# A change to a kernel

A Trainium2 kernel in raw Bass. Each change is traced through the code before it is run; then its result is given, and at the end why.

## The inputs

From the reference program:

~~~python
D_MODEL = 1024
BATCH = 1
SEQ = 256
DEPTH = 1
HEAD_DIM = 64
FOX_HEADS = 8
NSA_HEADS = 8
NSA_GROUPS = 2
NSA_HPG = NSA_HEADS // NSA_GROUPS
BRANCH_WIDTH = 512
N_BRANCH = 2
N_NSA_BRANCH = 3
ROPE_DIM = HEAD_DIM // 4
ROPE_THETA = 500000.0
Q_BLOCK = 128
CMP_LEN = 32
CMP_STRIDE = 16
CMP_HIDDEN = 2 * HEAD_DIM
SLC_LEN = 64
SLC_TOP = 16
WINDOW = 512
FORGET_BIAS_INIT = 4.0
FORCED_SCORE = 1e9
NEG_INF = -1e30
PEER_HEADS = 8
N_KEYS = 128
N_EXPERTS = N_KEYS * N_KEYS
PEER_QDIM = 256
PEER_TOPK = 16
PEER_CHUNK = 128
RMS_EPS = 1e-6
KV_WIDTH = NSA_GROUPS * HEAD_DIM
IN_SPLITS = (BRANCH_WIDTH, BRANCH_WIDTH, BRANCH_WIDTH, FOX_HEADS, BRANCH_WIDTH,
             KV_WIDTH, KV_WIDTH, KV_WIDTH, KV_WIDTH, KV_WIDTH, KV_WIDTH,
             NSA_HEADS * N_NSA_BRANCH, N_BRANCH * D_MODEL)
D_IN = sum(IN_SPLITS)
DELTA_HEAD_DIM = 128
DELTA_WIDTH = D_MODEL // 2
N_DELTA_HEADS = DELTA_WIDTH // DELTA_HEAD_DIM
SHORT_CONV = 5
CHUNK = 64
POOL_WINDOWS = (2, 4, 8, 16)
def setup_inputs(seed=0):
    out = dict(first_inputs(seed))
    for name, value in second_inputs(seed + 1).items():
        if name != "x":
            out[name + "_2"] = value
    return out
def setup_inputs(seed=0):
    import zlib
    import numpy as np
    out = dict(_drawn_inputs(seed))
    spreads = {}
    factors = {'norm_mix': 4.918,
     'fox_f_bias': 16.986,
     'nsa_cmp_pos': 7.747,
     'norm_ffn': 17.191,
     'norm_mix_w_2': 3.113,
     'head_norm_w_2': 5.809,
     'pool_scale_2': 4.03,
     'norm_ffn_w_2': 4.252,
     'norm_final_w_2': 8.081}
    for name, (base, spread) in spreads.items():
        noise = np.random.default_rng([zlib.crc32(name.encode()), seed]).standard_normal(out[name].shape)
        drawn = base * np.exp(spread * noise) if base else spread * noise
        out[name] = __import__('jax').numpy.asarray(drawn.astype(out[name].dtype))
    for name, factor in factors.items():
        out[name] = (out[name] * factor).astype(out[name].dtype)
    return out
~~~

## The kernel

This version passes the check below. Parts that the changes do not touch are left out, as marked.

~~~python
import concourse.bass as bass
from concourse import mybir
from contextlib import ExitStack
F32 = mybir.dt.float32
F32R = mybir.dt.float32r
U32 = mybir.dt.uint32
ALU = mybir.AluOpType
ACT = mybir.ActivationFunctionType
AX = mybir.AxisListType
P = 128
D = 1024
KB = D // P
S = 256
NT = S // P
HW = 1024
PW = 2048
BANK = 512
# ... lines 18 to 20 left out
TOPK = 16
NKEYS = 128
NEXP, CAP = 16, 32
EPS = 1e-6
# ... lines 25 to 28 left out
    def __init__(self, eng, sem, n=0):
        self.eng, self.sem, self.n = eng, sem, n
# ... lines 31 to 58 left out
def build_kernel(nc, A, out):
    ctx = ExitStack()
    with ctx:
        def sb(stack, name, shape, dt=F32):
            return stack.enter_context(nc.sbuf_tensor(name, shape, dt))
        stage_sems = []
        def lasting_sem(name):
            return ctx.enter_context(nc.semaphore(name))
        def sem(name):
            stage_sems.append(nc.alloc_semaphore(name))
            return stage_sems[-1]
# ... lines 70 to 74 left out
        ident = sb(ctx, "ident", [P, P])
# ... lines 76 to 78 left out
        ps = ctx.enter_context(nc.psum_tensor("ps", [P, 8, BANK], F32))
# ... lines 80 to 91 left out
        def link(eng, name, s):
            old = links.get(name)
            links[name] = Link(eng, s, old.n if old else 0)
            return links[name]
        class T:
            pass
        T.nc, T.A, T.ctx, T.sb, T.sem, T.link, T.ps = nc, A, ctx, sb, sem, link, ps
        T.chain_act, T.chain_dve = chain_act, chain_dve
        T.ident, T.h, T.gains, T.ss = ident, h, gains, ss
        T.out, T.arena = out, arena
        T.ring1_tile = ring1_tile
        T.ring1, T.ring2_sems, T.ring3_sems = ring1, ring2_sems, ring3_sems
        def stream1(g):
            return A["stream1"][g]
        T.stream1 = stream1
        def stream2(g):
            return A["stream2"][g]
        T.stream2 = stream2
        x_loaded = sem("x_loaded")
        with nc.Block() as block:
# ... lines 112 to 117 left out
            def _(act):
                act.dma_start(gains[:, :, :], A["gains"]).then_inc(consts_loaded, 16)
                act.dma_start(ident[:, :], A["ident"]).then_inc(consts_loaded, 16)
                act.wait_ge(consts_loaded, 32)
                act.wait_ge(x_loaded, 16)
        T.hT, T.conv_w, T.ab_w = hT, conv_w, ab_w
        T.ring2 = Ring([arena[:, i * PW:(i + 1) * PW] for i in range(RING2)], *ring2_sems)
        second = Carve(arena[:, RING2 * PW:])
        T.utok, T.pool_m, T.qkv = second(2, NT, 256), second(NT, 4, S), second(12, S)
        T.z = arena[:, 14 * PW:14 * PW + DHEADS * S].rearrange("p (h s) -> p h s", h=DHEADS)
        T.split_stack = ExitStack()
# ... lines 129 to 136 left out
    T.parts = r("h_parts", (2, KB, S))
    T.w_parts = r("w_parts", (2, 2, HW))
def front(T, name, gain, ring, g0, groups, small, refill, xs=None, late_gates=None):
    nc, ps, hT, h, ss = T.nc, T.ps, T.hT, T.h, T.ss
    sem = T.sem
    squares_done, mean_done, root_done, scaled = (sem(f"{name}_{s}") for s in ("squares", "mean", "root", "scaled"))
# ... lines 143 to 148 left out
    stack = ExitStack()
    if xs is None:
        xs = T.sb(stack, f"{name}_xs", [P, NT, D])
    def pieces_of(eng, body):
        done = 0
# ... lines 154 to 167 left out
    with nc.Block() as block:
# ... lines 169 to 172 left out
        def _(act):
# ... lines 174 to 176 left out
            nc.scalar.activation(ss[:, 2:4], ss[:, 2:4], ACT.Sqrt).then_inc(root_done, 1)
# ... lines 178 to 185 left out
            for b in range(TB):
                act.wait_ge(bank_ready, b + 1)
                for kk in range(2):
                    k = 2 * b + kk
                    nc.scalar.activation(hT[:, k, :], ps[:, b, kk * S:(kk + 1) * S], ACT.Copy,
                                         scale=T.gains[:, gain, k:k + 1]).then_inc(bank_free, 1)
# ... lines 192 to 214 left out
        def _(dve):
            link = T.link(dve, "dve", T.chain_dve)
            dve.wait_ge(squares_done, NT)
            nc.vector.tensor_scalar(ss[:, 2:4], ss[:, 0:2], 1.0 / D, EPS, ALU.mult, ALU.add).then_inc(mean_done, 1)
# ... lines 219 to 226 left out
            if n_split:
                split_low(0, 0)
                split_low(1, 0)
                for b in range(TB):
                    dve.wait_ge(h_high, b + 1)
                    two = slice(2 * b, 2 * b + 2)
# ... lines 233 to 298 left out
def mixer1(T):
    nc, A, ps, sem = T.nc, T.A, T.ps, T.sem
    stack = ExitStack()
    sb = lambda name, shape: T.sb(stack, name, shape)
    h, hT, ident, ring = T.h, T.hT, T.ident, T.ring1
# ... lines 304 to 326 left out
    def small(pe, done):
# ... lines 328 to 334 left out
        last.then_inc(done, 1)
    gate_high, gate_low, gate_done, gate_kept = [sem(f"merge_{n}") for n in ("high", "low", "done", "kept")]
# ... lines 337 to 377 left out
    def gate_keep(act, pair):
        act.wait_ge(gate_done, 2 * pair + 2)
        at = MERGE + 2 * pair
        nc.scalar.activation(proj[:, at:at + 2, :].rearrange("p b s -> p (b s)"), ps[:, 7, :], ACT.Copy).then_inc(gate_kept, 1)
    def gate_keep_late(dve, pair):
        dve.wait_ge(gate_done, 2 * pair + 2)
        at = MERGE + 2 * pair
        nc.vector.tensor_copy(proj[:, at:at + 2, :].rearrange("p b s -> p (b s)"), ps[:, 7, :]).then_inc(gate_kept, 1)
    with nc.Block() as block:
# ... lines 387 to 454 left out
        def _(act):
# ... lines 456 to 461 left out
            nc.scalar.activation(ft[:, 2, :], ft[:, 2, :], ACT.Ln, bias=1.0).then_inc(fe_ready, 1)
# ... lines 463 to 477 left out
        def _(dve):
            link = T.link(dve, "dve", T.chain_dve)
            nc.vector.memset(kb[:, :, :, NCMP:], 0.0).then_inc(kb_ready, 1)
            for j in range(2):
                tok = proj[:, KC + j, :].rearrange("p (a b) -> p a b", b=16)
                for lh in range(2):
                    nc.vector.tensor_tensor(
# ... lines 485 to 487 left out
                        ALU.add).then_inc(kb_ready, 1)
            nc.vector.tensor_scalar(ft[:, 0, :], ps[:, 4, 0:S], fbias[:, 0:1], None, ALU.add).then_inc(fz_ready, 1)
# ... lines 490 to 520 left out
FOX, CMP, SLC, WIN = range(4)
def attention(T, stack, proj, vtok, gates, clog, kcmp, vcmp, causal, mask_cmp, sel8,
              gate_split_high, gate_split_low, gate_unit, gate_keep, gate_keep_late):
    nc, A, ps, sem = T.nc, T.A, T.ps, T.sem
# ... lines 525 to 544 left out
    with nc.Block() as block:
# ... lines 546 to 554 left out
        def _(pe):
# ... lines 556 to 558 left out
            def score(n):
# ... lines 560 to 564 left out
                for hp in range(2):
                    pair = 2 * hg + hp
# ... lines 567 to 592 left out
            def values(n):
# ... lines 594 to 597 left out
                done = sum(1 for u in units[:n] if u[2] in (FOX, WIN))
                if first and done:
                    pe.wait_ge(out_sb, done)
# ... lines 601 to 614 left out
        def _(dve):
            link = T.link(dve, "dve", T.chain_dve)
            def mask_max(n):
# ... lines 618 to 627 left out
                nc.vector.tensor_tensor(quad(x), sc(n)[:, :, :, 0:w],
                                        m.unsqueeze(1).unsqueeze(1).broadcast_to([P, 2, 2, w]), ALU.add).then_inc(masked, 1)
# ... lines 630 to 632 left out
            def normalise(n):
# ... lines 634 to 645 left out
                nc.vector.tensor_tensor(x, x, stat[:, n % LB, 3, :].unsqueeze(2).broadcast_to([P, 4, w]), ALU.mult).then_inc(p_ready, 1)
# ... lines 647 to 689 left out
    T.yT, T.proj = yT, proj
def merge_and_peer(T):
    nc, A, ps, sem, ring = T.nc, T.A, T.ps, T.sem, T.ring1
    h, hT, ident = T.h, T.hT, T.ident
    arena, yT, proj = T.arena, T.yT, T.proj
    stack = ExitStack()
# ... lines 696 to 706 left out
    DIAGS, WQ = 8, 2 * HEADS
# ... lines 708 to 711 left out
    diag = carve(DIAGS, P)
# ... lines 713 to 715 left out
    ab, abf, i12 = carve(2, TOPK).bitcast(U32), carve(2, TOPK), carve(2, TOPK)
# ... lines 717 to 746 left out
    uses, turn, before = {}, [], []
# ... lines 748 to 759 left out
    dot_done, gelu_done, coef_ready, diag_ready, slot_free, peer_res = (sem(n) for n in (
# ... lines 761 to 774 left out
    f_high, f_low, f_done, f_kept = (sem(f"mix2_{n}") for n in ("high", "low", "done", "kept"))
# ... lines 776 to 781 left out
    with nc.Block() as block:
# ... lines 783 to 832 left out
        def _(pe):
# ... lines 834 to 912 left out
            def picks(j):
                for n in range(G * j, G * j + G):
                    t, first, last_pick = n // (PICKS // NT), n % (PICKS // NT) == 0, (n + 1) % (PICKS // NT) == 0
                    pe.wait_ge(diag_ready, n + 1)
# ... lines 917 to 996 left out
        def _(act):
# ... lines 998 to 1001 left out
            def squares(t, b):
                act.wait_ge(res_done, 2 * t + b + 1)
                cols = slice(b * BANK, (b + 1) * BANK)
                nc.scalar.activation(xs[:, t, cols], h[:, t, cols], ACT.Square,
                                     accum_out=ssq[:, 2 * t + b:2 * t + b + 1]).then_inc(squares_done, 1)
            def root(t):
                act.wait_ge(mean_done, t + 1)
                nc.scalar.activation(ssq[:, 8 + t:9 + t], ssq[:, 6 + t:7 + t], ACT.Sqrt).then_inc(root_done, 1)
            def evacuate(t):
                act.wait_ge(bank_ready, 2 * t + 1)
                for k in range(4):
                    nc.scalar.activation(hT[:, k, tok(t)], ps[:, 2 * t, k * P:(k + 1) * P], ACT.Copy,
                                         scale=T.gains[:, 1, k:k + 1]).then_inc(h_act, 1)
# ... lines 1015 to 1048 left out
            def second_root(t):
                act.wait_ge(fin_mean, t + 1)
                nc.scalar.activation(fss[:, t, 6:8], fss[:, t, 4:6], ACT.Sqrt).then_inc(fin_root, 1)
            def second_evacuate(t):
                act.wait_ge(fin_bank, 2 * t + 1)
                for k in range(4):
                    nc.scalar.activation(hT[:, k, tok(t)], ps[:, 4 * t, k * P:(k + 1) * P], ACT.Copy,
                                         scale=T.gains[:, 2, k:k + 1]).then_inc(fin_act, 1)
# ... lines 1057 to 1066 left out
            def coefficients(i):
# ... lines 1068 to 1072 left out
                for n in range(n0, n0 + size):
                    if n >= DIAGS:
                        act.wait_ge(slot_free, n - DIAGS + 1)
                    nc.scalar.activation(diag[:, n % DIAGS, :], ident[:, :], ACT.Copy,
                                         scale=coef[:, u % 2, n % TOPK:n % TOPK + 1]).then_inc(diag_ready, 1)
# ... lines 1078 to 1163 left out
            nc.scalar.activation(h[:, 1, :], gained[1], ACT.Copy, scale=fss[:, 1, 8:9]).then_inc(fin_row, 1)
# ... lines 1165 to 1172 left out
        def _(dve):
            link = T.link(dve, "dve", T.chain_dve)
            for c in range(4):
# ... lines 1176 to 1182 left out
                nc.vector.tensor_tensor(merged[:, 2 * c:2 * c + 2, :].rearrange("p b s -> p (b s)"),
                                        mt[:, c % 2, 0, :], mt[:, c % 2, 1, :], ALU.add).then_inc(merge_ready, 1)
            def residual(t, b):
# ... lines 1186 to 1190 left out
                nc.vector.tensor_tensor(x, x, ps[:, 4 + 2 * t + b, :], ALU.add).then_inc(res_done, 1)
            def mean(t):
# ... lines 1193 to 1195 left out
                nc.vector.scalar_tensor_tensor(ssq[:, 6 + t:7 + t], ssq[:, 2 * t + 1:2 * t + 2], 1.0 / D, ssq[:, 4 + t:5 + t],
                                               ALU.mult, ALU.add).then_inc(mean_done, 1)
            def scale(t):
# ... lines 1199 to 1237 left out
            def pairs(u):
# ... lines 1239 to 1243 left out
                flat = cand[:, :, :].rearrange("p i j -> p (i j)")
# ... lines 1245 to 1254 left out
            def experts_of(u):
# ... lines 1256 to 1260 left out
                nc.vector.scalar_tensor_tensor(idx[:, u % 3, :], i12[:, 0, :], float(NKEYS), i12[:, 1, :],
                                               ALU.mult, ALU.add).then_inc(idx_ready, 1)
            def dots(i):
                j, n0, size = groups[i]
                for n in range(n0, n0 + size):
                    u, k = n // TOPK, n % TOPK
                    dve.wait_ge(landed[place_of(n)], 16 * turn[n])
                    nc.vector.tensor_tensor_reduce(slot(n)[:, 0:D], slot(n)[:, 0:D], xrow(j // (QUADS // NT)), 1.0, 0.0,
                                                   ALU.mult, ALU.add, act_in[:, u % 2, k:k + 1]).then_inc(dot_done, 1)
# ... lines 1270 to 1278 left out
            def second_scale(t):
                dve.wait_ge(fin_root, t + 1)
                nc.vector.reciprocal(fss[:, t, 8:10], fss[:, t, 6:8]).then_inc(fin_inv, 1)
# ... lines 1282 to 1333 left out
            for j in range(1, QUADS):
                for n, i in enumerate(of_quad(j)):
# ... lines 1336 to 1343 left out
                    if n == 0 and j == QUADS // NT + 1:
                        dve.wait_ge(slot_free, FIRST)
                        nc.vector.tensor_tensor(h[:, 0, :], h[:, 0, :], ps[:, 4:6, :].rearrange("p b d -> p (b d)"), ALU.add).then_inc(fin_h, 1)
# ... lines 1347 to 1350 left out
                    if n == 0 and j == QUADS // NT + 4:
# ... lines 1352 to 1355 left out
                        nc.vector.scalar_tensor_tensor(fss[:, 0, 5:6], fss[:, 0, 4:5], EPS, fss[:, 0, 2:3], ALU.mult, ALU.add).then_inc(fin_mean, 1)
# ... lines 1357 to 1369 left out
            for b in range(2):
# ... lines 1371 to 1375 left out
                nc.vector.tensor_tensor(h[:, 1, cols], h[:, 1, cols], ps[:, 6 + b, :], ALU.add).then_inc(fin_h, 1)
# ... lines 1377 to 1386 left out
            link(nc.vector.scalar_tensor_tensor(fss[:, 1, 4:5], fss[:, 1, 1:2], 1.0 / D, fss[:, 1, 0:1], ALU.mult, ALU.add))
            link(nc.vector.scalar_tensor_tensor(fss[:, 1, 2:3], fss[:, 1, 4:5], EPS, fss[:, 1, 2:3], ALU.mult, ALU.add))
            nc.vector.scalar_tensor_tensor(fss[:, 1, 5:6], fss[:, 1, 3:4], 1.0 / D, fss[:, 1, 2:3], ALU.mult, ALU.add).then_inc(fin_mean, 1)
# ... lines 1390 to 1397 left out
class ExpertRing:
# ... lines 1399 to 1406 left out
    def arrived(self, eng, i, pair=0):
        eng.wait_ge(self.loaded[i % RING3], 16 * (i // RING3 + 1) + pair * (16 * PAIR // RING3))
DHEADS, DK, CH = 4, 128, 64
NU = NT * 2 * DHEADS
# ... lines 1411 to 1414 left out
def second_block(T):
    nc, A, ps, sem = T.nc, T.A, T.ps, T.sem
    h, hT, ident = T.h, T.hT, T.ident
    ring = T.ring2
    high = T.arena[:, RING2 * PW:]
    T.expert_ring = ExpertRing(T.arena, *T.ring3_sems)
    stack = ExitStack()
    sb = lambda name, *shape: T.sb(stack, name, [P, *shape])
    utok, pool_m, qkv, z = T.utok, T.pool_m, T.qkv, T.z
    more = Carve(high[:, 8192:])
    vT = more(DHEADS, S)
    more(NT, D)
    dp = more(4, S)
    more(DHEADS, S)
    oT = more(KB, S)
# ... lines 1430 to 1432 left out
    ones = sb("ones", P)
# ... lines 1434 to 1436 left out
    head_norm = sb("head_norm", 1)
    a_log = sb("a_log", 8)
    dt_bias = sb("dt_bias", 8)
    tok2 = sb("tok2", 2, NT, DHEADS, P)
    loads = [(pool_m, "pool_m"), (masks[:, :, :, :], "masks"), (inc[:, :, :], "inc"), (inc_own[:, :, :], "inc_own"),
             (decay_mask[:, :, :], "decay_mask"), (eye_own[:, :], "eye_own"), (same_chunk[:, :], "same_chunk"), (ones[:, :], "ones"),
             (pool_w[:, :, :], "pool_w"),
             (pool_scale[:, :], "pool_scale"), (head_norm[:, :], "head_norm"), (a_log[:, :], "a_log"),
             (dt_bias[:, :], "dt_bias")]
    c2 = sem("second_consts")
# ... lines 1447 to 1462 stand in the diff
        def _(sync):
            for dst, name in loads:
                sync.dma_start(dst, A[name]).then_inc(c2, 16)
        @block.scalar
        def _(act):
            link = T.link(act, "act", T.chain_act)
            for b in range(12):
                nc.scalar.activation(part(b // 4)[:, b % 4, :], qkv[:, b, :], ACT.Copy, scale=conv_w[:, b, 2:3]).then_inc(centre, 1)
            act.wait_ge(ab_ps, 1)
            ab = ps[:, 4, 0:32].rearrange("p (t d c h) -> p t d c h", t=NT, d=2, c=2)
            nc.scalar.activation(abr[:, 0, :, :, :], ab[:, :, :, 0, :], ACT.Copy).then_inc(a_in, 1)
            nc.scalar.activation(beta, ab[:, :, :, 1, :], ACT.Sigmoid).then_inc(ab_in, 1)
            for i in range(2):
                act.wait_ge(conv_done, i + 1)
                nc.scalar.activation(part(i), part(i), ACT.Silu).then_inc(silu_done, 1)
# ... lines 1478 to 1488 stand in the diff
            act.wait_ge(c2, 16 * len(loads))
            link(nc.scalar.activation(abr[:, 1, :, :, :], abr[:, 0, :, :, :], ACT.Abs))
            link(nc.scalar.activation(abr[:, 1, :, :, :], abr[:, 1, :, :, :], ACT.Exp, scale=-1.0))
            nc.scalar.activation(a_log[:, :], a_log[:, :], ACT.Exp).then_inc(al_exp, 1)
            nc.scalar.activation(abr[:, 1, :, :, :], abr[:, 1, :, :, :], ACT.Ln, bias=1.0).then_inc(g_exp, 1)
            for b in range(2):
                act.wait_ge(kv_ps, b + 1)
                nc.scalar.activation(tok2[:, 0, b, :, :], ps[:, 4 + b, :].rearrange("p (h d) -> p h d", h=DHEADS), ACT.Copy)
# ... lines 1497 to 1499 left out
            act.wait_ge(conv_done, 3)
            nc.scalar.activation(part(2), part(2), ACT.Silu).then_inc(v_silu, 1)
            act.wait_ge(pool2_ps, 1)
            for i in range(4):
                nc.scalar.activation(oT[:, 4 + i, :], ps[:, 2 + i // 2, (i % 2) * S:(i % 2 + 1) * S], ACT.Copy, scale=pool_scale[:, i:i + 1])
        @block.vector
        def _(dve):
            link = T.link(dve, "dve", T.chain_dve)
            def convolve(i, blocks, done):
                for tap in (0, 1, 3, 4):
                    off = tap - 2
                    lo, hi = max(0, -off), min(S, S - off)
                    for b in blocks:
                        y = part(i)[:, b % 4, lo:hi]
                        last = nc.vector.scalar_tensor_tensor(y, qkv[:, b, lo + off:hi + off], conv_w[:, b, tap:tap + 1], y,
                                                              ALU.mult, ALU.add)
                    if tap < 4 or not done:
# ... lines 1517 to 1524 stand in the diff
            dve.wait_ge(a_in, 1)
            dve.wait_ge(c2, 16 * len(loads))
            dtb = dt_bias[:, :].rearrange("p (d h) -> p d h", d=2).unsqueeze(1).broadcast_to([P, NT, 2, DHEADS])
            nc.vector.tensor_tensor(abr[:, 0, :, :, :], abr[:, 0, :, :, :], dtb, ALU.add).then_inc(g_in, 1)
            flat = qkT.rearrange("p c h s -> p (c h) s")
# ... lines 1530 to 1545 stand in the diff
            link(nc.vector.scalar_tensor_tensor(abr[:, 2, :, :, :], abr[:, 0, :, :, :], 0.0, abr[:, 1, :, :, :], ALU.max, ALU.add))
            dve.wait_ge(al_exp, 1)
            alb = a_log[:, :].rearrange("p (d h) -> p d h", d=2).unsqueeze(1).broadcast_to([P, NT, 2, DHEADS])
            nc.vector.scalar_tensor_tensor(g_, abr[:, 2, :, :, :], -1.0, alb, ALU.mult, ALU.mult)
            for b in range(2):
                dve.wait_ge(kv_ps, 3 + b)
                nc.vector.tensor_copy(tok2[:, 1, b, :, :], ps[:, 6 + b, :].rearrange("p (h d) -> p h d", h=DHEADS))
        @block.tensor
        def _(pe):
            for t in range(NT):
                for k in range(KB):
                    last = nc.tensor.matmul(ps[:, 4, t * 16:(t + 1) * 16], hT[:, k, t * P:(t + 1) * P], ab_w[:, k, :],
                                            start=(k == 0), stop=(k == KB - 1))
            last.then_inc(ab_ps, 1)
            def token_input(n, t):
                w = ring.piece(8 + n).rearrange("p (k c) -> p k c", k=KB)
                for k in range(KB):
                    last = nc.tensor.matmul(ps[:, 2 + n, t * S:(t + 1) * S], hT[:, k, t * P:(t + 1) * P], w[:, k, :],
# ... lines 1564 to 1584 stand in the diff
                                            pool_m[:, t, i, :], start=(t == 0), stop=(t == NT - 1))
                last.then_inc(pool_ps, 1)
            pe.wait_ge(ab_in, 1)
            pe.wait_ge(kv_ready, 4)
            for b in range(2):
                for hd in range(DHEADS):
                    last = nc.tensor.transpose(ps[:, 4 + b, hd * P:(hd + 1) * P], qkT[:, 1, hd, b * P:(b + 1) * P], ident[:, :])
                last.then_inc(kv_ps, 1)
            pe.wait_ge(pool_sb, 1)
# ... lines 1594 to 1596 left out
            pe.wait_ge(v_silu, 1)
            for b in range(2):
                for hd in range(DHEADS):
                    last = nc.tensor.transpose(ps[:, 6 + b, hd * P:(hd + 1) * P], vT[:, hd, b * P:(b + 1) * P], ident[:, :])
                last.then_inc(kv_ps, 1)
    delta(T, stack, z, oT, masks, inc, inc_own, decay_mask, eye_own, same_chunk, ones, head_norm, tok2, qkT, beta, g_)
def delta(T, stack, z, oT, masks, inc, inc_own, decay_mask, eye_own, same_chunk, ones, head_norm, tok2, qkT, beta, g_):
    nc, A, ps, sem = T.nc, T.A, T.ps, T.sem
    h, ident, ring = T.h, T.ident, T.ring2
    low_c = Carve(T.low[:, :])
    high_c = Carve(T.arena[:, RING2 * PW:])
    kb_, vb, kdec, qdec = (low_c(NU, P) for _ in range(4))
    by_unit = lambda: high_c(2, NT, DHEADS, CH)
    at, qkm, x_, xT = (by_unit() for _ in range(4))
    eg_at = high_c.at
    eg = high_c(2, 2, NT, DHEADS * CH)
    src = Carve(T.low[:, :])
    g_src, b_src = src(2, NT, DHEADS, CH), src(2, NT, DHEADS, CH)
    scal = T.sb(stack, "scal", [P, 6, NU])
    egl = T.sb(stack, "egl", [P, NT, 2, 2, DHEADS])
    grp = lambda x, b: x[:, 4 * b:4 * b + 4, :]
    own = lambda x, b: x[:, b % 2, b // 2, :, :]
    bank4 = lambda b: ps[:, b, :].rearrange("p (h c) -> p h c", h=DHEADS)
    bank_own = lambda b: ps[:, b, 0:DHEADS * CH].rearrange("p (h c) -> p h c", h=DHEADS)
    halves = [slice(0, CH), slice(CH, P)]
# ... lines 1622 to 1627 left out
    with nc.Block() as block:
        @block.vector
        def _(dve):
            link = T.link(dve, "dve", T.chain_dve)
            full = [P, NT, DHEADS, CH]
            for d in range(2):
                nc.vector.tensor_tensor(g_src[:, d, :, :, :], g_[:, :, d, :].unsqueeze(3).broadcast_to(full),
                                        inc_own[:, d, :].unsqueeze(1).unsqueeze(1).broadcast_to(full), ALU.mult).then_inc(src_ready, 1)
# ... lines 1636 to 1638 left out
            for d in range(2):
                nc.vector.tensor_tensor(b_src[:, d, :, :, :], beta[:, :, d, :].unsqueeze(3).broadcast_to(full),
                                        eye_own[:, :].unsqueeze(1).unsqueeze(1).broadcast_to(full), ALU.mult).then_inc(src_ready, 1)
            cum = scal[:, 0, :].rearrange("p (t d h) -> p t d h", t=NT, d=2)
            for d in range(2):
# ... lines 1644 to 1647 left out
                nc.vector.scalar_tensor_tensor(rows, rows, 0.0, decay_mask[:, d, :].unsqueeze(1).broadcast_to([P, NT * DHEADS, CH]),
                                               ALU.min, ALU.add).then_inc(d2_in, 1)
# ... lines 1650 to 1688 left out
        def _(pe):
# ... lines 1690 to 1697 left out
            for d in range(2):
                for ch, rows in enumerate(halves):
                    nc.tensor.matmul(ps[:, 2 * ch + d, :], ones[rows, :], side(g_src, d)[rows], start=True, stop=True).then_inc(row_ps, 1)
# ... lines 1701 to 1719 left out
    with nc.Block() as block:
# ... lines 1721 to 1780 left out
        def _(dve):
            eye = eye_own[:, :].unsqueeze(1).broadcast_to([P, 4, CH])
            for n in range(STEPS):
# ... lines 1784 to 1794 left out
                    nc.vector.tensor_tensor(own(xT, b), own(xT, b), bank_own(3 + 2 * (n % 2)), ALU.subtract).then_inc(x_done, 1)
                if 8 <= n < 16:
                    g = n % 4
                    dst, src, by = ((kb_, tok2[:, 0], scal[:, 3, :]), (vb, tok2[:, 1], all_units(beta)))[n // 4 - 2]
                    nc.vector.tensor_tensor(grp(dst, g), src[:, g // 2, :, :],
                                            by[:, 4 * g:4 * g + 4].unsqueeze(2).broadcast_to([P, 4, P]), ALU.mult)
    later = Carve(T.arena[:, RING2 * PW + eg_at:])
    wT, u_ = later(NU, P), later(NU, P)
    by_side = lambda x: x.rearrange("p (d q) c -> p d q c", d=2)
# ... lines 1804 to 1814 stand in the diff
        t, lo = c // 2, CH * (c % 2)
        return c, (2 * t + d) * 4, slice(lo, lo + CH), t, c % 2
    with nc.Block() as block:
        @block.tensor
        def _(pe):
            for b in range(4):
                for q in range(4):
                    u = 4 * b + q
                    for ch, rows in enumerate(halves):
                        last = nc.tensor.matmul(ps[:, 3 * (b % 2) + ch, q * CH:(q + 1) * CH], kb_[rows, u, :], own(xT, b)[rows, q, :],
                                                start=True, stop=True)
                last.then_inc(wu_ps, 1)
# ... lines 1827 to 1831 left out
                last.then_inc(wu_ps, 1)
                if b >= 1:
                    pe.wait_ge(w_sb, b)
                    pe.wait_ge(u_sb, b)
            pe.wait_ge(w_sb, 4)
            def outputs(st, d):
                c, u0, cols, t, half = place(st, d)
                n = 2 * st + d
                if n >= 2:
                    pe.wait_ge(o_sb, n - 1)
# ... lines 1842 to 1846 left out
                last.then_inc(o_ps, 1)
            for st in range(4):
                if st:
                    for d in range(2):
                        c, u0, cols, t, half = place(st, d)
                        pe.wait_ge(s_sb, 2 * (st - 1) + d + 1)
# ... lines 1853 to 1855 left out
                        last.then_inc(v_ps, 1)
                    outputs(st - 1, 1)
                for d in range(2 if st < 3 else 0):
                    c, u0, cols, t, half = place(st, d)
                    pe.wait_ge(v_sb, 2 * st + d + 1)
                    for q in range(4):
                        last = nc.tensor.matmul(ps[:, 6 + d, q * P:(q + 1) * P], kdec[cols, u0 + q, :], vnew[st % 2][cols, d, q, :],
                                                start=True, stop=True)
                    last.then_inc(s_ps, 1)
                pe.wait_ge(v_sb, 2 * st + 1)
# ... lines 1866 to 1882 stand in the diff
                for n, d, c, u0, cols, t, half in both:
                    if st:
                        dve.wait_ge(v_ps, n - 1)
                        if st >= 2:
                            dve.wait_ge(o_ps, n - 3)
                        nc.vector.tensor_tensor(vnew[st % 2][cols, d, :, :], u_[cols, u0:u0 + 4, :], bank4(2 + d)[cols],
                                                ALU.subtract).then_inc(v_sb, 1)
                    else:
                        nc.vector.tensor_copy(vnew[0][cols, d, :, :], u_[cols, u0:u0 + 4, :]).then_inc(v_sb, 1)
                for n, d, c, u0, cols, t, half in both:
                    if st == 3:
                        continue
                    dve.wait_ge(s_ps, n + 1)
                    if st == 0:
                        nc.vector.tensor_copy(state[1][:, d, :, :], bank4(6 + d)).then_inc(s_sb, 1)
                    else:
                        dve.wait_ge(s_sb, n - 1)
                        for q in range(4):
                            last = nc.vector.scalar_tensor_tensor(state[st + 1][:, d, q, :], state[st][:, d, q, :],
# ... lines 1902 to 1919 stand in the diff
                act.wait_ge(wu_ps, 2 * b + 1)
                both = ps[:, 3 * (b % 2):3 * (b % 2) + 2, 0:DHEADS * CH].rearrange("p a (h c) -> p h a c", h=DHEADS)
                nc.scalar.activation(grp(wT, b).rearrange("p h (a c) -> p h a c", a=2), both, ACT.Copy).then_inc(w_sb, 1)
            for n, (st, d) in enumerate(steps):
                c, u0, cols, t, half = place(st, d)
# ... lines 1925 to 1934 stand in the diff
        def _(sync):
            for i in range(RING2):
                sync.wait_ge(ring.used, G2_EXP - RING2 + i + 1)
                sync.dma_start(T.expert_ring.piece(i), A["experts_in"][0, i // KB, i % KB]).then_inc(T.expert_ring.loaded[i], 16)
        @block.tensor
        def _(pe):
            for c in range(4):
                ring.arrived(pe, G2_OUT + c)
                w = ring.piece(G2_OUT + c).rearrange("p (k c) -> p k c", k=KB)
                for t in range(NT):
                    for k in range(KB):
                        last = nc.tensor.matmul(ps[:, c, t * S:(t + 1) * S], oT[:, k, t * P:(t + 1) * P], w[:, k, :],
# ... lines 1947 to 1949 left out
        def _(dve):
            for c in range(4):
                dve.wait_ge(ring.used, G2_OUT + c + 1)
                x = h[:, :, 256 * c:256 * (c + 1)]
                nc.vector.tensor_tensor(x, x, ps[:, c, :].rearrange("p (t c) -> p t c", t=NT), ALU.add).then_inc(res2, 1)
    stack.close()
    experts(T)
def experts(T):
    nc, A, ps, sem = T.nc, T.A, T.ps, T.sem
    h, hT, ident, ring = T.h, T.hT, T.ident, T.expert_ring
    expert_stack = ExitStack()
    low2 = T.sb(expert_stack, "low2", [P, 3 * PW])
    low_c, over_xs, over_hT = Carve(low2), Carve(low2), Carve(hT[:, :, :].rearrange("p k s -> p (k s)"))
    xs = low_c(NT, D)
    xg = low_c(KB, NEXP * CAP)
# ... lines 1965 to 1967 left out
    yb, sg, hh = over_xs(D), over_xs(BANK), over_xs(BANK)
    hidT = over_hT(4, P)
    stack = ExitStack()
    sb = lambda name, *shape: T.sb(stack, name, [P, *shape])
    router_w, ones, iota_s, tokid = sb("router_w", KB, NEXP), sb("ones2", P), sb("iota_s", S), sb("tokid", NT)
# ... lines 1973 to 1976 left out
    diag = T.sb(stack, "diag", [NEXP, NEXP, CAP])
# ... lines 1978 to 1980 left out
    loads = [(router_w[:, :, :], "router_w"), (ones[:, :], "ones"), (iota_s[:, :], "iota_s"), (tokid[:, :], "tokid")]
# ... lines 1982 to 1987 left out
    def small(pe, done):
# ... lines 1989 to 1993 left out
        last.then_inc(done, 1)
    front(T, "ec", 3, T.ring2, G2_EXP, [], small, refill, xs=xs)
    ex_sub, ex_exp, ex_p, pt_ps, pt_sb, rep_ready, cols_ps, bc_ps, oh_ready, xg_ps, xg_sb = (sem(f"ec_{n}") for n in (
        "sub", "exp", "p", "pt_ps", "pt_sb", "rep", "cols_ps", "bc_ps", "oh", "xg_ps", "xg_sb"))
    xe_ready, xs_high, xs_low = sem("ec_xe"), sem("ec_xs_high"), sem("ec_xs_low")
    with nc.Block() as block:
        @block.vector
        def _(dve):
# ... lines 2002 to 2004 left out
            nc.vector.tensor_tensor(probs[:, :, :], lgt, st[:, 0, :].unsqueeze(2).broadcast_to([P, NT, NEXP]), ALU.subtract).then_inc(ex_sub, 1)
# ... lines 2006 to 2008 left out
            nc.vector.tensor_tensor(probs[:, :, :], probs[:, :, :], st[:, 2, :].unsqueeze(2).broadcast_to([P, NT, NEXP]), ALU.mult).then_inc(ex_p, 1)
# ... lines 2010 to 2012 left out
            for r in range(CAP // 8):
                eight = slice(8 * r, 8 * r + 8)
# ... lines 2015 to 2022 left out
            nc.vector.tensor_tensor(diag[:, :, :], place_f[:, :].unsqueeze(1).broadcast_to([NEXP, NEXP, CAP]),
                                    ident[0:NEXP, 0:NEXP].unsqueeze(2).broadcast_to([NEXP, NEXP, CAP]), ALU.mult).then_inc(rep_ready, 1)
            dve.wait_ge(cols_ps, 1)
            nc.vector.tensor_copy(cols[:, :, :], ps[:, 6, 0:2 * NEXP].rearrange("p (a e) -> p a e", a=2))
            dve.wait_ge(bc_ps, 1)
# ... lines 2028 to 2032 left out
        def _(act):
# ... lines 2034 to 2036 left out
            for k in range(KB):
                act.wait_ge(xg_ps, k + 1)
                nc.scalar.activation(xg[:, k, :], ps[:, k % 4, :], ACT.Copy, scale=T.gains[:, 3, k:k + 1]).then_inc(xg_sb, 1)
# ... lines 2040 to 2044 left out
        def _(pe):
# ... lines 2046 to 2053 left out
            nc.tensor.matmul(ps[:, 7, :], ones[0:NEXP, :], diag[:, :, :].rearrange("p e s -> p (e s)"), start=True, stop=True).then_inc(bc_ps, 1)
# ... lines 2055 to 2073 left out
    with nc.Block() as block:
        @block.sync
        def _(sync):
            def load(q, pair):
                r = q % PER
                e = pair * 2 + q // PER
                sync.wait_ge(ring.used, pair * PAIR + (q - RING3 + 1))
# ... lines 2081 to 2138 left out
        def _(act):
            with act.Fori(0, NEXP) as e:
# ... lines 2141 to 2144 left out
                for half in range(2):
                    act.wait_ge(ring.used, used(2 * KB + 4 * (half + 1), e))
                    nc.scalar.activation(yb[:, half * BANK:(half + 1) * BANK], ps[:, 6 + half, :], ACT.Copy).then_inc(y_ready, 1)
# ... lines 2148 to 2156 left out
            nc.scalar.activation(ss[:, 2:4], ss[:, 2:4], ACT.Sqrt).then_inc(o_root, 1)
            act.wait_ge(o_gained, 2)
            act.wait_ge(o_recip, 1)
            nc.scalar.activation(h[:, 1, :], gained, ACT.Copy, scale=ss[:, 3:4]).then_inc(o_normed[1], 1)
        @block.vector
        def _(dve):
# ... lines 2163 to 2174 left out
            for half in range(2):
                for t in range(NT):
                    cols_h = slice(half * BANK, (half + 1) * BANK)
                    dve.wait_ge(out_ps, 2 * half + t + 1)
                    nc.vector.tensor_tensor(h[:, t, cols_h], h[:, t, cols_h], ps[:, 2 * t + half, :], ALU.add).then_inc(h_ready, 1)
            dve.wait_ge(o_squares, 4)
            link(nc.vector.tensor_tensor(ss[:, 0:2], ssq[:, 0:2], ssq[:, 2:4], ALU.add))
            nc.vector.tensor_scalar(ss[:, 2:4], ss[:, 0:2], 1.0 / D, EPS, ALU.mult, ALU.add).then_inc(o_mean, 1)
            dve.wait_ge(o_root, 1)
            nc.vector.reciprocal(ss[:, 2:4], ss[:, 2:4]).then_inc(o_recip, 1)
# ... lines 2185 to 2196 left out
def host_arrays(inputs):
# ... lines 2198 to 2268 left out
    for lev in range(LEVELS):
        b = 1 << lev
        pair = i[:, None] // (2 * b) == i[None, :] // (2 * b)
# ... lines 2272 to 2296 left out
        return np.stack([cos, sin], axis=1)
# ... lines 2298 to 2328 left out
~~~

## The check

Each version is built for the chip and then run in the instruction-level simulator with its race detector on. The run must end, and the outputs must be finite and agree with the reference within bounds. A version can fail by a data race, a semaphore race, a deadlock, NaN or inf, wrong values, a read of memory that it has not written, or a refusal by the build. The simulator fills memory that was never written with NaN and refuses most reads of bytes that still belong to an earlier tile.

## Change 1, to the kernel above

~~~diff
--- before.py
+++ after.py
@@ -1447,16 +1447,17 @@
     T.low = T.sb(stack, "low", [P, 4 * PW])
     low_c = Carve(T.low)
     sq = low_c(8, S)
-    rs = low_c(4, BANK)
-    eps_c = sb("eps_c", 2)
+    diag = low_c(16, P)
+    rs = sb("rs", 16)
     qk_high = Carve(high)
     qk_high(6144)
     qkT = qk_high(2, DHEADS, S)
     part = lambda i: (qkT[:, i, :, :], qkT[:, i, :, :], vT[:, :, :])[i] if i < 2 else vT[:, :, :]
     abr = sb("abr", 6, NT, 2, DHEADS)
     beta, g_ = abr[:, 4, :, :, :], abr[:, 5, :, :, :]
-    centre, conv_done, silu_done, sq_ready, ss_ps, root, kv_ready, kv_ps, v_silu, ab_in, eps_set, ab_ps, utok_sb = (sem(f"conv_{n}") for n in (
-        "centre", "done", "silu", "sq", "ss_ps", "root", "ready", "kv_ps", "v_silu", "ab", "eps", "ab_ps", "utok_sb"))
+    centre, conv_done, silu_done, sq_ready, ss_ps, ss_sb, root, diag_ready, bc_ps, kv_ready, kv_ps, v_silu, ab_in, ab_ps, utok_sb = (sem(f"conv_{n}") for n in (
+        "centre", "done", "silu", "sq", "ss_ps", "ss_sb", "root", "diag", "bc_ps", "ready", "kv_ps", "v_silu", "ab",
+        "ab_ps", "utok_sb"))
     pool_ps, pool_sb, pool2_ps, g_in, g_exp, al_exp, a_in = (sem(f"pl_{n}") for n in ("ps", "sb", "ps2", "g_in", "g_exp", "al_exp", "a_in"))
     with nc.Block() as block:
         @block.sync
@@ -1478,11 +1479,9 @@
                 if i == 0:
                     act.wait_ge(ring.used, 9)
                     nc.scalar.activation(utok[:, 0, :, :].rearrange("p t c -> p (t c)"), ps[:, 2, :], ACT.Copy).then_inc(utok_sb, 1)
-            act.wait_ge(eps_set, 2)
-            for j in range(4):
-                act.wait_ge(ss_ps, j + 1)
-                nc.scalar.activation(rs[:, j, :], ps[:, (0, 1, 5, 6)[j], :], ACT.Sqrt, bias=eps_c[:, 1 - j // 2:2 - j // 2],
-                                     scale=(float(DK), 1.0)[j // 2]).then_inc(root, 1)
+            for i in range(2):
+                act.wait_ge(ss_sb, i + 1)
+                nc.scalar.activation(rs[:, 8 * i:8 * i + 8], rs[:, 8 * i:8 * i + 8], ACT.Sqrt, scale=(float(DK), 1.0)[i]).then_inc(root, 1)
             act.wait_ge(ring.used, 10)
             nc.scalar.activation(utok[:, 1, :, :].rearrange("p t c -> p (t c)"), ps[:, 3, :], ACT.Copy).then_inc(utok_sb, 1)
             act.wait_ge(g_in, 1)
@@ -1517,8 +1516,6 @@
                         link(last)
                     else:
                         last.then_inc(conv_done, 1)
-            nc.vector.memset(eps_c[:, 0:1], EPS).then_inc(eps_set, 1)
-            nc.vector.memset(eps_c[:, 1:2], EPS * DK).then_inc(eps_set, 1)
             for i in range(2):
                 dve.wait_ge(centre, 4 * (i + 1))
                 convolve(i, range(4 * i, 4 * i + 4), True)
@@ -1530,16 +1527,22 @@
             for i in range(2):
                 dve.wait_ge(silu_done, i + 1)
                 half = flat[:, 4 * i:4 * i + 4, :]
-                for a in range(2):
-                    pair = slice(4 * i + 2 * a, 4 * i + 2 * a + 2)
-                    nc.vector.tensor_tensor(sq[:, pair, :], flat[:, pair, :], flat[:, pair, :], ALU.mult).then_inc(sq_ready, 1)
+                nc.vector.tensor_tensor(sq[:, 4 * i:4 * i + 4, :], half, half, ALU.mult).then_inc(sq_ready, 1)
             dve.wait_ge(centre, 12)
             convolve(2, (8, 9), False)
-            for j in range(4):
-                dve.wait_ge(root, j + 1)
-                link(nc.vector.reciprocal(rs[:, j, :], rs[:, j, :]))
-                two = flat[:, 2 * j:2 * j + 2, :]
-                nc.vector.tensor_tensor(two, two, rs[:, j, :].rearrange("p (a s) -> p a s", a=2), ALU.mult).then_inc(kv_ready, 1)
+            eight = lambda i: slice(8 * i, 8 * i + 8)
+            for i in range(2):
+                dve.wait_ge(ss_ps, i + 1)
+                nc.vector.tensor_scalar(rs[:, eight(i)], ps[:, 7, eight(i)], EPS, None, ALU.add).then_inc(ss_sb, 1)
+            for i in range(2):
+                dve.wait_ge(root, i + 1)
+                link(nc.vector.reciprocal(rs[:, eight(i)], rs[:, eight(i)]))
+                nc.vector.tensor_tensor(diag[:, eight(i), :], ident[:, :].unsqueeze(1).broadcast_to([P, 8, P]),
+                                        rs[:, eight(i)].unsqueeze(2).broadcast_to([P, 8, P]), ALU.mult).then_inc(diag_ready, 1)
+            for b in range(4):
+                dve.wait_ge(bc_ps, b + 1)
+                two = flat[:, 2 * b:2 * b + 2, :]
+                nc.vector.tensor_tensor(two, two, ps[:, (0, 1, 5, 6)[b], :].rearrange("p (a s) -> p a s", a=2), ALU.mult).then_inc(kv_ready, 1)
             convolve(2, (10, 11), True)
             dve.wait_ge(g_in, 1)
             dve.wait_ge(g_exp, 1)
@@ -1564,21 +1567,30 @@
                                             start=(k == 0), stop=(k == KB - 1))
                 if t == NT - 1:
                     last.then_inc(ring.used, 1)
-            def squares(j):
-                pe.wait_ge(sq_ready, j + 1)
-                nc.tensor.matmul(ps[:, (0, 1, 5, 6)[j], :], ones[:, :], sq[:, 2 * j:2 * j + 2, :].rearrange("p a s -> p (a s)"),
-                                 start=True, stop=True).then_inc(ss_ps, 1)
+            def squares(i):
+                pe.wait_ge(sq_ready, i + 1)
+                for a in range(4 * i, 4 * i + 4):
+                    for t in range(NT):
+                        last = nc.tensor.matmul(ps[:, 7, a * NT + t:a * NT + t + 1], sq[:, a, t * P:(t + 1) * P], ones[:, 0:1],
+                                                start=True, stop=True)
+                last.then_inc(ss_ps, 1)
+            def spread(b):
+                pe.wait_ge(diag_ready, b // 2 + 1)
+                nc.tensor.matmul(ps[:, (0, 1, 5, 6)[b], :], ones[:, :], diag[:, 4 * b:4 * b + 4, :].rearrange("p a c -> p (a c)"),
+                                 start=True, stop=True).then_inc(bc_ps, 1)
             ring.arrived(pe, 8)
             token_input(0, 0)
             token_input(0, 1)
             ring.arrived(pe, 9)
             token_input(1, 0)
             pe.wait_ge(c2, 16 * len(loads))
-            for j in range(4):
-                squares(j)
+            squares(0)
+            squares(1)
             token_input(1, 1)
+            for b in range(4):
+                spread(b)
             pe.wait_ge(utok_sb, 2)
-            pe.wait_ge(root, 4)
+            pe.wait_ge(kv_ready, 2)
             for i in range(4):
                 for t in range(NT):
                     last = nc.tensor.matmul(ps[:, i // 2, (i % 2) * S:(i % 2 + 1) * S], utok[:, i // 2, t, (i % 2) * P:(i % 2 + 1) * P],
@@ -1804,11 +1816,11 @@
     vnew = [tok2[:, 0, :, :, :], by_side(kb_[:, 8:16, :])]
     state = [None, tok2[:, 1, :, :, :], by_side(vb[:, 0:8, :]), by_side(vb[:, 8:16, :])]
     od = Carve(T.arena[:, RING2 * PW + 8192:])(2, DHEADS, S)
-    wu_ps, w_sb, u_sb, v_ps, v_sb, s_ps, s_sb, o_ps, o_sb, on_sq, on_ps, on_rt, o_ready = (sem(f"scan_{n}") for n in (
-        "wu_ps", "w_sb", "u_sb", "v_ps", "v_sb", "s_ps", "s_sb", "o_ps", "o_sb", "on_sq", "on_ps", "on_rt", "o_ready"))
-    eps_set = sem("scan_eps")
-    eps_o = T.sb(stack, "eps_o", [P, 1])
-    orn = kb_[:, 0:8, :].rearrange("p (b a) c -> p b (a c)", b=2)
+    wu_ps, w_sb, u_sb, v_ps, v_sb, s_ps, s_sb, o_ps, o_sb, o_sum, on_sq, on_ps, on_ms, on_rt, on_r, o_ready = (sem(f"scan_{n}") for n in (
+        "wu_ps", "w_sb", "u_sb", "v_ps", "v_sb", "s_ps", "s_sb", "o_ps", "o_sb", "o_sum", "on_sq", "on_ps", "on_ms", "on_rt", "on_r", "o_ready"))
+    on_diag, on_bc = sem("scan_on_diag"), sem("scan_on_bc")
+    orn = T.sb(stack, "orn", [P, 8])
+    odiag = kb_[:, 0:8, :]
     steps = [(st, d) for st in range(4) for d in range(2)]
     def place(st, d):
         c = st if d == 0 else 3 - st
@@ -1866,17 +1878,22 @@
                 outputs(st, 0)
             pe.wait_ge(v_sb, 8)
             outputs(3, 1)
+            pe.wait_ge(on_sq, 1)
+            for hd in range(DHEADS):
+                for t in range(NT):
+                    last = nc.tensor.matmul(ps[:, 0, hd * NT + t:hd * NT + t + 1], od[:, 1, hd, t * P:(t + 1) * P], ones[:, 0:1],
+                                            start=True, stop=True)
+            last.then_inc(on_ps, 1)
             for b in range(2):
-                pe.wait_ge(on_sq, b + 1)
-                nc.tensor.matmul(ps[:, b, :], ones[:, :], od[:, 1, 2 * b:2 * b + 2, :].rearrange("p a s -> p (a s)"),
-                                 start=True, stop=True).then_inc(on_ps, 1)
+                pe.wait_ge(on_diag, b + 1)
+                nc.tensor.matmul(ps[:, 2 + b, :], ones[:, :], odiag[:, 4 * b:4 * b + 4, :].rearrange("p a c -> p (a c)"),
+                                 start=True, stop=True).then_inc(on_bc, 1)
         @block.vector
         def _(dve):
             link = T.link(dve, "dve", T.chain_dve)
             for b in range(4):
                 dve.wait_ge(wu_ps, 2 * b + 2)
                 nc.vector.tensor_copy(grp(u_, b), bank4(3 * (b % 2) + 2)).then_inc(u_sb, 1)
-            nc.vector.memset(eps_o[:, :], EPS).then_inc(eps_set, 1)
             dve.wait_ge(u_sb, 4)
             for st in range(4):
                 both = [(2 * st + d, d, *place(st, d)) for d in range(2)]
@@ -1902,18 +1919,21 @@
                                                                   egl[:, t, d, half, q:q + 1], bank4(6 + d)[:, q, :], ALU.mult, ALU.add)
                         last.then_inc(s_sb, 1)
             dve.wait_ge(o_sb, 8)
-            two = lambda x, b: x[:, 2 * b:2 * b + 2, :]
             o, sqd = od[:, 0, :, :], od[:, 1, :, :]
+            link(nc.vector.tensor_tensor(o, o, sqd, ALU.add))
+            nc.vector.tensor_tensor(sqd, o, o, ALU.mult).then_inc(on_sq, 1)
+            dve.wait_ge(on_ps, 1)
+            nc.vector.tensor_scalar(orn[:, :], ps[:, 0, 0:8], 1.0 / DK, EPS, ALU.mult, ALU.add).then_inc(on_ms, 1)
+            link(nc.vector.scalar_tensor_tensor(o, o, head_norm[:, 0:1], z[:, :, :], ALU.mult, ALU.mult))
+            dve.wait_ge(on_rt, 1)
+            link(nc.vector.reciprocal(orn[:, :], orn[:, :]))
             for b in range(2):
-                link(nc.vector.tensor_tensor(two(o, b), two(o, b), two(sqd, b), ALU.add))
-                nc.vector.tensor_tensor(two(sqd, b), two(o, b), two(o, b), ALU.mult).then_inc(on_sq, 1)
+                nc.vector.tensor_tensor(odiag[:, 4 * b:4 * b + 4, :], ident[:, :].unsqueeze(1).broadcast_to([P, 4, P]),
+                                        orn[:, 4 * b:4 * b + 4].unsqueeze(2).broadcast_to([P, 4, P]), ALU.mult).then_inc(on_diag, 1)
             for b in range(2):
-                dve.wait_ge(on_sq, b + 1)
-                link(nc.vector.scalar_tensor_tensor(two(o, b), two(o, b), head_norm[:, 0:1], two(z, b), ALU.mult, ALU.mult))
-            for b in range(2):
-                dve.wait_ge(on_rt, b + 1)
-                link(nc.vector.reciprocal(orn[:, b, :], orn[:, b, :]))
-                nc.vector.tensor_tensor(two(oT, b), two(o, b), orn[:, b, :].rearrange("p (a s) -> p a s", a=2), ALU.mult).then_inc(o_ready, 1)
+                dve.wait_ge(on_bc, b + 1)
+                nc.vector.tensor_tensor(oT[:, 2 * b:2 * b + 2, :], o[:, 2 * b:2 * b + 2, :], ps[:, 2 + b, :].rearrange("p (a s) -> p a s", a=2),
+                                        ALU.mult).then_inc(o_ready, 1)
         @block.scalar
         def _(act):
             for b in range(4):
@@ -1925,10 +1945,8 @@
                 act.wait_ge(o_ps, n + 1)
                 nc.scalar.activation(od[:, d, :, c * CH:(c + 1) * CH], ps[:, 4 + d, 0:S].rearrange("p (h s) -> p h s", h=4),
                                      ACT.Copy).then_inc(o_sb, 1)
-            act.wait_ge(eps_set, 1)
-            for b in range(2):
-                act.wait_ge(on_ps, b + 1)
-                nc.scalar.activation(orn[:, b, :], ps[:, b, :], ACT.Sqrt, bias=eps_o[:, 0:1], scale=1.0 / DK).then_inc(on_rt, 1)
+            act.wait_ge(on_ms, 1)
+            nc.scalar.activation(orn[:, :], orn[:, :], ACT.Sqrt).then_inc(on_rt, 1)
     res2 = sem("res2")
     with nc.Block() as block:
         @block.sync
~~~

### Trace

1. The hunks in order, without judgement.
- Buffers of `second_block`: `rs` leaves `low` and becomes `sb("rs", 16)`. `diag = low_c(16, P)` takes its place and `eps_c` goes. Semaphores `ss_sb`, `diag_ready` and `bc_ps` are added and `eps_set` goes.
- ACT: four 512-column Sqrt reads of PSUM become two 8-column Sqrts in place on `rs`.
- DVE: the eps memsets go. There are two squares instead of four. Added are two `tensor_scalar` reads of bank 7, two reciprocals, two diagonal builds and four products from banks 0, 1, 5, 6.
- PE: `squares(i)` writes sixteen single columns of bank 7 in two batches. `spread(b)` writes banks 0, 1, 5, 6. The pool wait changes from `root` 4 to `kv_ready` 2.
- Scan: new `orn` [P, 8], `odiag = kb_[:, 0:8, :]`, new semaphores. PE sums into bank 0 and spreads into banks 2, 3. DVE and ACT follow the same scheme.

2. Names and space. The conv tuple has fifteen targets: centre, conv_done, silu_done, sq_ready, ss_ps, ss_sb, root, diag_ready, bc_ps, kv_ready, kv_ps, v_silu, ab_in, ab_ps, utok_sb. Fifteen strings stand against them in that order. The scan tuple has sixteen and sixteen; `o_sum` and `on_r` are never used, which costs nothing in ordering. In `low`, `sq` takes 8*256 = 2048 words and `diag` 16*128 = 2048, the same 4096 of 8192 as before. Growth elsewhere is a few words. The total of live semaphores cannot be formed from the printed lines.

3. Is the arithmetic of the first norm preserved? `squares` has lhsT `sq[:, a, t*P:(t+1)*P]` and rhs `ones[:, 0:1]`, so the output is [128 tokens, 1], the sum over the head dimension, in column `a*NT + t`. At i=0, a is 0..3 and the columns are 0..7 (q); at i=1 they are 8..15 (k). DVE adds EPS. ACT takes the root with scale 128 for q and 1 for k, giving sqrt(128*(ss+EPS)) and sqrt(ss+EPS). The removed code used bias `eps_c[:, 1:2]` = EPS*DK for j=0,1 and EPS for j=2,3. The values are equal.

4. Does the spread put each factor in the right column? `diag[:, c, :]` is ident times `rs[:, c]` per partition. The all-ones product sums over partitions, so output column (c, m) holds `rs[m, c]` on every partition. For b=0, c=0..3 means a=0,1 with t=0,1, the layout of `flat[:, 0:2, :]`. For b=3, c=12..15 means a=6,7. The four diagonals fill 512 fp32 columns, exactly one bank. `diag_ready` is asked for at b//2+1 = 1,1,2,2, matching the eight-column halves.

5. Start flags in bank 7. Each `start=True` clears the written bits of the whole bank in the quadrants written, not the data (the Trainium skill, "PSUM — Partial Sum Buffer"). None of the sixteen matmuls accumulates on an earlier one, so columns 0..7 keep their values through the second batch.

6. Who may touch bank 7 at once? `squares(0)` ends with `ss_ps` = 1. DVE then reads `ps[:, 7, eight(0)]` on `dve.wait_ge(ss_ps, 1)`. `squares(1)` waits only for `sq_ready` 2 and writes columns 8..15 of the same bank. DVE issues its second square, then `convolve(2, (8, 9), False)`, then waits for `ss_ps` 1. No wait makes the first read follow the second batch. The bytes differ: 0..7 against 8..15.

7. The same page says that PE writing and DVE reading one bank and quadrant in the same cycles is a collision, even at disjoint columns. Do they overlap in time? After the second square DVE has four taps of two blocks, eight `scalar_tensor_tensor` operations of about 254 to 256 columns. At 0.96 GHz one element per cycle, that is at least 2.1 us, plus fixed cost and the linked waits. PE runs eight one-column fp32 matmuls with 128-column weight loads in that period. The Trainium skill does not give a time for that fp32 sequence. The gap is therefore favourable but not proven by a semaphore. As a byte race it closes on disjoint columns; as a bank conflict it stays open.

8. DVE and ACT around `rs`. `tensor_scalar` writes the half with `ss_sb` i+1; ACT waits for that, roots in place and increments `root`; DVE waits `root` i+1. The reciprocal is linked before the diagonal reads it. DVE reads of `flat` for the squares are complete before the in-place product, since `bc_ps` follows from `sq_ready` through `ss_ps`, `root` and `diag_ready`.

9. Bank reuse. The pool matmuls write banks 0 and 1 after `pe.wait_ge(kv_ready, 2)`, and the readers are now the DVE products b=0,1, which raise `kv_ready` to 2. Bank 5 (b=2) and bank 6 (b=3) are rewritten by transposes only after `kv_ready` 4. Bank 7 is rewritten after the same wait, later than both `ss_sb` reads. Removing the `root` wait loses nothing, as ACT's Sqrts no longer read these banks.

10. Deadlock walk. PE: `token_input(0, *)`, `token_input(1, 0)`, `squares(0)`, `squares(1)`, `token_input(1, 1)`, `spread`. ACT after both Silus waits `ss_sb`, which needs only `ss_ps` from PE, and then `ring.used` 10, raised by `token_input(1, 1)`. That call waits on nothing from ACT. `spread` needs `diag_ready`, from DVE after `root`; DVE then waits `bc_ps`. There is no cycle.

11. Scan buffers. `odiag` overlays `kb_[:, 0:8]`, read by PE in the `wu` matmuls; DVE has waited `wu_ps` 8 before its steps. `vnew[1]` lies in `kb_[:, 8:16]`, disjoint. Bank 0 was last read by ACT, covered by `pe.wait_ge(w_sb, 4)`. Banks 2 and 3 were last read by DVE, covered by `pe.wait_ge(v_sb, 8)`.

12. Scan order. DVE waits `o_sb` 8, adds into `o` linked, squares into `sqd`, `on_sq` 1. PE writes eight columns and gives `on_ps` 1 once, so bank 0 has no second batch. DVE makes `orn` = ss/128 + EPS with `on_ms`, ACT roots it with `on_rt`, DVE takes the reciprocal linked and builds the diagonals. The gain product overwrites `o`, whose earlier reader finished before `on_ps`; PE reads `sqd` only. `on_bc` b+1 covers bank 2+b, and DVE reading bank 2 while PE writes bank 3 uses different banks. Column `hd*NT + t` matches `oT[:, 2b:2b+2]`. The value is the old one.

13. Operands. The one-column fp32 moving operand and PSUM output start at 4-byte multiples. Each DVE product has one PSUM input, and the diagonal builds have two SBUF inputs starting at partition 0. The build has nothing visible to refuse.

14. Weighing. Values, byte ordering, counts and waits all hold. The riskiest new access is the DVE read of `ps[:, 7, eight(0)]` beside `squares(1)`: as bytes it closes on the disjoint columns of `eight(i)`, while as a bank conflict only the intervening `convolve(2, (8, 9), False)` separates them. The forecast is a pass, with a bank conflict on bank 7 as the main alternative.

Verdict before the run: it passes the check (chance of passing: 63 in 100).

### Result

The version failed with a data race.

~~~text
PsumBankConflict: PSUM bank conflict (core 0): DVE READ(ps) and the earlier PE WRITE(ps) both use PSUM bank 7, partitions 0-31, and nothing orders them: the earlier instruction is PE instruction #2929 and engine DVE is only synchronized with PE instructions through #2921.
Prior Instruction I-8122 :  PE Matmult out=[dt.float32@ps_set+3599:[[4096, 128], [1, 1]]] in=[dt.float32@ones_set:[[128, 128], [1, 1]], dt.float32@low_set+1920:[[8192, 128], [1, 128]]] start_tensor_calc=True stop_tensor_calc=True tile_size=(128, 128) tile_position=(0, 0)  update:S[conv_ss_ps]++1
Current Instruction I-8020 : DVE TensorScalarPtr wait:S[conv_ss_ps]>=1 out=[dt.float32@rs_set:[[16, 128], [1, 8]]] in=[dt.float32@ps_set+3584:[[4096, 128], [1, 8]], 0.000001] op0=AluOpType.add reverse0=False op1=AluOpType.bypass reverse1=False apply_transpose=False is_tensor_scalar_addr=False is_scalar_tensor_tensor=False is_tensor_tensor_scan=False negate_second_output=False  update:S[conv_ss_sb]++1
~~~

## Trying a fix

Steps 6 and 7 found it: DVE's read at 3584 (bank 7, columns 0..7) waits for `ss_ps` 1, PE #2921; #2929, at 3599, closes `squares(1)` in that bank. The repair must put the first read behind both batches; `ss_ps` 2 does so without another bank.

~~~diff
--- before.py
+++ after.py
@@ -1533,5 +1533,5 @@
             eight = lambda i: slice(8 * i, 8 * i + 8)
             for i in range(2):
-                dve.wait_ge(ss_ps, i + 1)
+                dve.wait_ge(ss_ps, 2)
                 nc.vector.tensor_scalar(rs[:, eight(i)], ps[:, 7, eight(i)], EPS, None, ALU.add).then_inc(ss_sb, 1)
             for i in range(2):
~~~

Both reads of bank 7 now follow all sixteen one-column matmuls. `squares(1)` needs only `sq_ready` 2, which DVE raises before this wait, so no cycle forms. The next printed writes to bank 7 wait for `kv_ready` 4. The scan sums in one batch, and both spreads use one bank per product. The remaining risk is a second fault in the later scan or in its values, hidden by the early stop. Chance of passing: 88 in 100.

The patched version passed the check.

The run confirms that waiting for `ss_ps` 2 before the first read closes the reported conflict, and that no later fault stops the check; the patched version was not run on a chip. The patch cures the fault and keeps the whole change. It gives up the overlap of DVE's first read with `squares(1)`, which one shared bank does not permit. The word "must" in the try is too strong: a wait on PE for `ss_sb` 1 before `squares(1)` would also order the pair; that was not run. The printed scan sums in one batch and shows no second place to mend.

## Why change 1 failed

The rule comes from the Trainium skill ("PSUM — Partial Sum Buffer"): engines are kept apart per bank and quadrant, not per address. Before the change each `squares(j)` wrote its own bank from `(0, 1, 5, 6)[j]`, so a reader of one batch never shared a bank with the next.

An overlap on a chip would raise an error and could return wrong data. Eight convolution instructions stand before the read, but they separate the two only if PE reaches `squares(1)` early enough. PE may still be held by `ring.arrived(pe, 9)` or by `token_input(1, 0)`; DVE can then be waiting already when the first batch ends, and its read can start beside the second batch. Not run.

The trace in hindsight. Step 6 found the exact pair and step 7 cited the deciding rule. Step 7 then weighed timing: "The gap is therefore favourable but not proven by a semaphore." Step 14 turned that into a pass and said "Values, byte ordering, counts and waits all hold", against its own open item.

It was assumed that a likely time gap would satisfy a detector of missing order. `pe.wait_ge(sq_ready, i + 1)` beside `dve.wait_ge(ss_ps, i + 1)` already showed that the first read had no order against the second batch.

Step 7 also counts the gap as if PE were free to run `squares(1)` as soon as `sq_ready` reached 2. It left out the arrival and the matmuls that stand before `squares(0)` on PE, so the time of the convolution does not show that the gap is favourable.

To carry over. When a change gathers results in one PSUM bank, check that any two accesses by different engines to the same bank and quadrant, reads and writes alike, are ordered by a chain of waits or a draining barrier. Disjoint columns or a convenient delay do not supply that order.
